# A change to a kernel

A Trainium2 kernel in raw Bass. Each change is traced through the code before it is run; then its result is given, and at the end why.

## The inputs

From the reference program:

~~~python
D_MODEL = 1024
BATCH = 1
SEQ = 1024
DEPTH = 1
DEC_BATCH = 8
DEC_SEQ = 1
PAST_LEN = 8192
PAGE_SIZE = 128
CHUNK = 128
A_HEADS = 8
A_WIDTH = D_MODEL
A_HEAD_DIM = A_WIDTH // A_HEADS
POOL_WINDOWS = (2, 4, 8, 16)
POOL_GROUPS = len(POOL_WINDOWS)
B_WIDTH = D_MODEL // 2
B_GROUP_DIM = B_WIDTH // POOL_GROUPS
B_OUT_GROUP = D_MODEL // POOL_GROUPS
W_MAX = max(POOL_WINDOWS)
POOL_STATE = W_MAX - 1
PROJ_COLS = 2 * A_WIDTH + B_WIDTH + 2 * D_MODEL
N_EXPERT_GROUPS = 4
EXPERTS_PER_GROUP = 8
N_EXPERTS = N_EXPERT_GROUPS * EXPERTS_PER_GROUP
TOP_K_IN_GROUP = 2
D_EXPERT = 128
N_MOD = 6
EPS = 1e-6
kernel_name = "hybrid_chunkgmlp_pool_hmoe_step"
_drawn_inputs = setup_inputs
def setup_inputs(seed: int = 0) -> dict:
    key = jax.random.key(seed)
    ks = jax.random.split(key, 32)
    f32 = jnp.float32
    nrm = lambda k, shape, s: jax.random.normal(k, shape, f32) * s
    gain = lambda k, shape: 1.0 + 0.1 * jax.random.normal(k, shape, f32)
    L = DEPTH
    return {
        "x_prompt": nrm(ks[0], (BATCH, SEQ, D_MODEL), 1.0),
        "x_sample": nrm(ks[1], (DEC_BATCH, DEC_SEQ, D_MODEL), 1.0),
        "c_prompt": nrm(ks[2], (BATCH, D_MODEL), 1.0),
        "c_sample": nrm(ks[3], (DEC_BATCH, D_MODEL), 1.0),
        "state_pool": nrm(ks[4], (L, DEC_BATCH, POOL_STATE, B_WIDTH), 1.0),
        "w_ada": nrm(ks[5], (L, D_MODEL, N_MOD * D_MODEL), 0.3 * D_MODEL ** -0.5),
        "b_ada": nrm(ks[6], (L, N_MOD * D_MODEL), 0.02),
        "g_pre_mix": gain(ks[7], (L, D_MODEL)),
        "g_post_mix": gain(ks[8], (L, D_MODEL)),
        "g_pre_ffn": gain(ks[9], (L, D_MODEL)),
        "g_post_ffn": gain(ks[10], (L, D_MODEL)),
        "w_in": nrm(ks[11], (L, D_MODEL, PROJ_COLS), D_MODEL ** -0.5),
        "ln_v_g": gain(ks[12], (L, A_WIDTH)),
        "ln_v_b": nrm(ks[13], (L, A_WIDTH), 0.02),
        "w_spatial": nrm(ks[14], (L, A_HEADS, CHUNK, CHUNK), CHUNK ** -0.5),
        "b_spatial": gain(ks[15], (L, A_HEADS, CHUNK)),
        "w_pool": nrm(ks[16], (L, POOL_GROUPS, B_GROUP_DIM, B_OUT_GROUP), B_GROUP_DIM ** -0.5),
        "pool_scale": gain(ks[17], (L, D_MODEL)),
        "w_out": nrm(ks[18], (L, D_MODEL, D_MODEL), D_MODEL ** -0.5),
        "w_router_grp": nrm(ks[19], (L, D_MODEL, N_EXPERT_GROUPS), D_MODEL ** -0.5),
        "b_router_grp": nrm(ks[20], (L, N_EXPERT_GROUPS), 0.01),
        "w_router_exp": nrm(ks[21], (L, D_MODEL, N_EXPERTS), D_MODEL ** -0.5),
        "b_router_exp": nrm(ks[22], (L, N_EXPERTS), 0.01),
        "w_exp_gate": nrm(ks[23], (L, N_EXPERTS, D_MODEL, D_EXPERT), D_MODEL ** -0.5),
        "w_exp_up": nrm(ks[24], (L, N_EXPERTS, D_MODEL, D_EXPERT), D_MODEL ** -0.5),
        "w_exp_down": nrm(ks[25], (L, N_EXPERTS, D_EXPERT, D_MODEL), D_EXPERT ** -0.5),
    }
def setup_inputs(seed=0):
    import zlib
    import numpy as np
    out = dict(_drawn_inputs(seed))
    spreads = {}
    factors = {'g_post_ffn': 3.259,
     'ln_v_b': 2.774,
     'b_spatial': 2.685,
     'b_router_grp': 5.039,
     'b_router_exp': 4.071}
    for name, (base, spread) in spreads.items():
        noise = np.random.default_rng([zlib.crc32(name.encode()), seed]).standard_normal(out[name].shape)
        drawn = base * np.exp(spread * noise) if base else spread * noise
        out[name] = __import__('jax').numpy.asarray(drawn.astype(out[name].dtype))
    for name, factor in factors.items():
        out[name] = (out[name] * factor).astype(out[name].dtype)
    return out
~~~

## The kernel

This version passes the check below. Parts that the changes do not touch are left out, as marked.

~~~python
from contextlib import ExitStack
import concourse.bass as bass
from concourse import mybir
F32 = mybir.dt.float32
F32R = mybir.dt.float32r
BF16 = mybir.dt.bfloat16
U32 = mybir.dt.uint32
ALU = mybir.AluOpType
ACT = mybir.ActivationFunctionType
AX_X = mybir.AxisListType.X
P = 128
EPS = 1e-6
PAST_ALL = 1 << 20
def wait(eng, sem, value):
    if isinstance(value, int) and value <= 0:
        return
    eng.wait_ge(sem, value)
def wait_apart(eng, sem, value, passed):
    eng.wait_ge(sem, value)
    eng.sem_inc(passed, 1)
def wait_apart_if(eng, sem, value, passed):
    if isinstance(value, int) and value <= 0:
        return
    wait_apart(eng, sem, value, passed)
def run_steps(eng, step, first, last, loop_from, loop_to, many=2):
    assert (loop_to - loop_from) % many == 0
    for q in range(first, loop_from):
        step(q, q % many, q // many, False)
    with eng.Fori(0, (loop_to - loop_from) // many) as i:
        for s in range(many):
            q0 = loop_from + s
            step(i * many + q0, q0 % many, i + q0 // many, True)
    for q in range(loop_to, last):
        step(q, q % many, q // many, False)
# ... lines 35 to 45 left out
def trunk_step(nc, x_prompt, x_sample, c_prompt, c_sample, state_pool, w_ada, b_ada, g_pre_mix,
# ... lines 47 to 50 left out
    _, SEQ, D = x_prompt.shape
    NS = x_sample.shape[0]
    KD = D // P
    NT = SEQ // P
    TOK = SEQ + NS
    NC = NS + 1
    PRM = NS
    AW = D
# ... lines 59 to 70 left out
    NE = w_exp_gate.shape[1]
    FE = w_exp_gate.shape[3]
# ... lines 73 to 76 left out
    h2_dram = nc.dram_tensor("h2", [TOK, D], F32).ap()
    list_dram = nc.dram_tensor("token_lists", [SLOTS * NE, 2], U32).ap()
    out_dram = nc.dram_tensor("expert_outs", [2 * TOK, D], F32).ap()
    merged_dram = nc.dram_tensor("merged", [KD, P, SEQ], F32).ap()
    with ExitStack() as ctx:
        def sem(name):
# ... lines 83 to 89 stand in the diff
        ident = keep("ident", [P, P], F32)
        vecT = keep("vecT", [P, NMOD + 5 * KD], F32)
        cT = keep("cT", [P, KD, NC], F32)
        modT = keep("modT", [P, NMOD, NC], F32)
        A1T = keep("A1T", [P, KD, NC], F32)
# ... lines 95 to 108 left out
        rowsT = keep("rowsT", [P, 4, KD, NC], F32)
        sel = keep("sel", [NC, P], F32)
# ... lines 111 to 117 left out
        gix = keep("gix", [P, 8], U32)
# ... lines 119 to 123 left out
        eix = keep("eix", [P, 8], U32)
# ... lines 125 to 140 left out
        pos = keep("pos", [P, 2], F32)
        lrow = [keep(f"lrow{i}", [P, 1], U32) for i in range(2)]
        tid = keep("tid", [P, 1], F32)
# ... lines 144 to 150 stand in the diff
        ms2 = keep("ms2", [P, 4], F32)
        rs2 = keep("rs2", [P, 4], F32)
        big = Place(nc, keep.end, END)
        hT_hi = big("hT_hi", [P, KD, TOK], F32R)
        lo_at = big.at
        hT_lo = big("hT_lo", [P, KD, TOK], F32R)
        early = Place(nc, lo_at, big.at)
        adaV = early("adaV", [P, 4, KD, 256], F32)
        v = Place(nc, big.at, END)
        wv_hi = v("wv_hi", [P, KD, AW], F32R)
        wv_lo = v("wv_lo", [P, KD, AW], F32R)
        wv_raw = v("wv_raw", [P, 2, AW], F32)
# ... lines 163 to 171 left out
        c9 = early("c9", [NC, D], F32)
        sc9 = early("sc9", [NC, D], F32)
# ... lines 174 to 179 left out
        dT = f("dT", [P, NG, TOK], F32)
# ... lines 181 to 208 left out
        rws = w("rws", [NC, 4, D], F32)
# ... lines 210 to 225 left out
        RING = 8
        e = Place(nc, ring_at, moe_at)
        wgu = [e(f"wgu{i}", [P, 2, KD, FE], F32) for i in range(RING)]
        wd = [e(f"wd{i}", [P, D], F32) for i in range(RING)]
        e = Place(nc, moe_at, END)
# ... lines 231 to 238 stand in the diff
        f1 = e("f1", [P, 2, D], F32)
        ff = e("ff", [P, 2, D], F32)
        fj = e("fj", [P, D], F32)
        fo = e("fo", [P, 2, D], F32)
        PS = ctx.enter_context(nc.psum_tensor("PS", [P, 8, 512], F32))
# ... lines 244 to 280 left out
        hg_in = sems("hg_in", HG)
        we_in = sems("we_in", RING)
        hg_tr = sem("hg_tr")
        hgT_a = sem("hgT_a")
        hgT_b = sem("hgT_b")
# ... lines 286 to 293 stand in the diff
        o_in = sem("o_in")
        o_gather = sem("o_gather")
        o_pe = sem("o_pe")
        o_act = sem("o_act")
        o_dve = sem("o_dve")
# ... lines 299 to 307 left out
        pool_passed = sem("pool_passed")
        sp_tr = sem("sp_tr")
        vfs_in = sems("vfs_in", 2)
        small_in = sem("small_in")
# ... lines 312 to 330 left out
        w_hi_k = sem("w_hi_k")
        w_lo_k = sem("w_lo_k")
# ... lines 333 to 372 left out
        CH = 256
        CPM = CH // P
        NADA_V = 2 * D // CH
        NADA_F = NMOD // CPM - NADA_V
# ... lines 377 to 390 left out
        def f_over(eng):
            eng.wait_ge(blk_mm, NG + 3 * HD)
            eng.wait_ge(yb_mm, HD + TWO)
            eng.wait_ge(mod_made, NADA_V + HD)
# ... lines 395 to 400 left out
        def _(sp):
            def ada_chunk(n, slot, ring):
                wait(sp, ada_mm, n - 3)
                sp.dma_start(ring[:, slot], w_ada_k[:, :, bass.ds(n * CH, CH)]).then_inc(ada_in[slot], 16)
            def x_tile(q, par, half, looped):
# ... lines 406 to 408 left out
                else:
                    sp.dma_start(xbuf[:, par, :], xp[bass.ds(q - 1, 1)].rearrange("a p d -> p (a d)")
                                 ).then_inc(x_in[par], 16)
            def v_store(q, par, looped):
                wait(sp, v_made, q + 1)
                if not looped and q == 0:
                    sp.dma_start(chunk_v[0, :, 0, :], vg[0:NS, par, :]).then_inc(v_out[par], 16)
# ... lines 416 to 430 stand in the diff
                if looped or q >= 3:
                    v_store(q - 3, 1 - par, looped)
            run_steps(sp, step, 2, NQ + 3, 4, 8)
# ... lines 434 to 443 left out
            for g in range(NG):
                load_block(g, g % 3, bass.ds(WCOL["p"] + g * P, P))
            def f_step(q, par, half, looped):
                for j, part in enumerate(("u", "ga", "gb")):
                    load_block(q * 3 + (NG + j), (NG + j) % 3, bass.ds(q * P + WCOL[part], P))
                sp.wait_ge(mix_mm, q + 1)
                sp.dma_start(vf[:, par], v_dram[:, :, bass.ds(q * P, P)].rearrange("t p c -> p t c")
                             ).then_inc(vf_in[par], 16)
                sp.dma_start(vfs[:, par], chunk_v[0, :, 0, bass.ds(q * P, P)]).then_inc(vfs_in[par], 16)
                sp.wait_ge(yb_mm, q + 1)
                sp.dma_start(wpl[:, par], w_pool[0, bass.ds(half, 1), :, par * P:(par + 1) * P]
                             .rearrange("g c o -> c (g o)")).then_inc(wpl_in[par], 16)
                for a in range(2):
                    ada_chunk(q * 2 + (NADA_V + a), 2 * par + a, adaF)
            run_steps(sp, f_step, 0, HD, 0, HD - 2)
# ... lines 459 to 462 left out
            for k in range(KD):
                wait(sp, w_lo_k, KD + k - 1 if k >= 2 else 0)
                sp.dma_start(wo_raw[:, k % 2, :], w_out[0, k * P:(k + 1) * P, :]).then_inc(w_in_rows[k % 2], 16)
            def load_x(q, par, looped):
# ... lines 467 to 469 left out
                else:
                    sp.dma_start(xw[:, par, :], xp[bass.ds(q - 1, 1)].rearrange("a p d -> p (a d)")
                                 ).then_inc(x_in[par], 16)
            def load_m(q, par, looped):
                wait(sp, ht_lo_made, q + (NQ - 1) if looped or q >= 2 else 0)
                sp.dma_start(mt[:, par], merged_dram[:, :, bass.ds((q - 1) * P, P)]
                             .rearrange("k p t -> p k t")).then_inc(mt_in[par], 16)
            def store_h2(q, par, looped):
                r = rows_of(q, looped)
                sp.wait_ge(h2_made, q + 1)
                dst = h2_dram[SEQ:TOK, :] if r == NS else (
                    h2_dram[0:SEQ, :].rearrange("(t p) d -> t p d", p=P)[bass.ds(q - 1, 1)]
# ... lines 482 to 491 left out
            run_steps(sp, w_step, 0, NQ + 1, 2, 8)
            sp.wait_ge(y_mm, NQ)
            sp.wait_ge(ht_lo_made, 2 * NQ)
            def load_expert(n, s, uses, looped):
                wait(sp, down_mm, n - (RING - 1))
                one = bass.ds(n, 1)
                sp.dma_start(wgu[s][:, 0], w_exp_gate[0, one].rearrange("a (p k) f -> p (a k) f", k=KD)
                             ).then_inc(we_in[s], 16)
                sp.dma_start(wgu[s][:, 1], w_exp_up[0, one].rearrange("a (p k) f -> p (a k) f", k=KD)
# ... lines 501 to 505 left out
            sp.dma_start(lst[:, :], LISTS[0:P, :]).then_inc(lst_in, 16)
            for n in range(1, RING):
                load_expert(n, n, 0, False)
            run_steps(sp, load_expert, RING, NE, RING, NE, RING)
            sp.wait_ge(down_mm, NE)
            sp.wait_ge(cnt_made, 2)
            for par in range(2):
                sp.wait_ge(eo_out[par], ROWS_OUT)
            fullest = sp.value_load(most_u[0:1, 0:1], min_val=0, max_val=TOK)
            with sp.If(fullest > P):
                with sp.Fori(1, NQ) as c:
                    with sp.Fori(0, NE) as x:
                        one = bass.ds(x, 1)
                        sp.dma_start(idx[0][:, :], LISTS[bass.ds(c * P, P), bass.ds(x * 2, 2)]).then_inc(o_in, 16)
                        sp.dma_start(wgu[0][:, 0], w_exp_gate[0, one].rearrange("a (p k) f -> p (a k) f", k=KD)
                                     ).then_inc(o_in, 16)
                        sp.dma_start(wgu[0][:, 1], w_exp_up[0, one].rearrange("a (p k) f -> p (a k) f", k=KD)
# ... lines 523 to 537 left out
            def store_y(q, par, half, looped):
# ... lines 539 to 543 left out
                else:
                    sp.dma_start(y_prompt[0, bass.ds((q - 1) * P, P), :], fo[:, par, :]).then_inc(y_out[par], 16)
            run_steps(sp, store_y, 0, NQ, 1, NQ - 2)
# ... lines 547 to 552 left out
        def _(pool):
            pool.memset(ident[:, :], 0.0).then_inc(consts, 1)
            pool.wait_ge(consts, 1)
            pool.affine_select(out=ident[:, :], in_=ident[:, :], compare_op=ALU.not_equal, fill=1.0,
# ... lines 557 to 576 left out
            def root(n, src, tmp, scale, made, tmp_made, out, out_made):
                wait_apart(pool, made, n + 1, pool_passed)
                pool.tensor_scalar(tmp, src, scale, EPS, ALU.mult, ALU.add).then_inc(tmp_made, 1)
# ... lines 580 to 588 left out
            def keep_h(q, par, looped):
                wait(pool, ht_lo_made, q + 1)
                if not looped and q == 0:
                    for src, dst in ((ht_hi, hT_hi), (ht_lo, hT_lo)):
                        pool.tensor_copy(dst[:, :, SEQ:TOK], src[par][:, :, 0:NS].bitcast(F32)).then_inc(hT_kept, 1)
                else:
                    at = bass.ds((q - 1) * P, P)
# ... lines 596 to 606 left out
            run_steps(pool, step, 0, NQ + 2, 4, 8)
# ... lines 608 to 611 left out
            def f_step(q, par, half, looped):
                pool.wait_ge(mg_made, q + 1)
                pool.dma_start(merged_dram[bass.ds(q, 1)].rearrange("a p t -> p (a t)"),
                               mg[:, par, :]).then_inc(mg_out[par], 16)
            run_steps(pool, f_step, 0, HD, 0, HD - 2)
# ... lines 617 to 624 left out
            def scatter(q, looped):
                r = rows_of(q, looped)
                wait_apart(pool, slot_made, q + 1, pool_passed)
                for k in range(2):
                    pool.indirect_dma_start(list_dram, bass.IndirectOffsetOnAxis(lrow[k][0:r, :], 0),
# ... lines 630 to 637 left out
            run_steps(pool, w_step, 0, NQ + 3, 4, 8)
# ... lines 639 to 641 left out
            for t in hg:
                z = pool.memset(t[:, :], 0.0)
            z.then_inc(hg_zero, 1)
# ... lines 645 to 672 stand in the diff
            for par in range(2):
                pool.wait_ge(eo_out[par], ROWS_OUT)
            fullest = pool.value_load(most_u[0:1, 0:1], min_val=0, max_val=TOK)
            with pool.If(fullest > P):
                with pool.Fori(1, NQ) as c:
                    with pool.Fori(0, NE) as x:
                        m = (c - 1) * NE + x
                        wait_apart(pool, o_in, m * 64 + 64, pool_passed)
# ... lines 681 to 687 stand in the diff
                        wait_apart(pool, o_out, m * 16 + 16, pool_passed)
            def f_root(q, par, looped):
                r = rows_of(q, looped)
                root(q + 2 * NQ, ss[0:r, par:par + 1], ms[0:r, par:par + 1], 1.0 / D, sum_made, sum_mean,
                     rstd[0:r, par:par + 1], sum_root)
# ... lines 693 to 700 stand in the diff
                act.dma_start(vecs[VEC[n]:VEC[n] + KD, :], g.rearrange("o (k p) -> (o k) p", p=P)
                              ).then_inc(vec_in, 16)
            act.wait_ge(consts, 3)
# ... lines 704 to 712 left out
            act.wait_ge(small_in, 32)
            act.activation(sc9[:, :], c9[:, :], ACT.Silu).then_inc(c_silu, 1)
            def x_norm(q, par, half, looped):
                rows = NS if not looped and q == 0 else P
                wait(act, x_in[par], half * 16 + 16)
                wait(act, xT_made, q)
                act.activation(xn[0:rows, :], xbuf[0:rows, par, :], ACT.Square,
                               accum_out=ss[0:rows, par:par + 1]).then_inc(sum_made, 1)
                wait(act, sum_root, q + 1)
                act.activation(xn[0:rows, :], xbuf[0:rows, par, :], ACT.Copy,
                               scale=rstd[0:rows, par:par + 1]).then_inc(x_normed, 1)
# ... lines 724 to 729 left out
            def v_gelu_of(q, par, half, looped):
                rows = NS if not looped and q == 0 else P
                wait(act, v_mm, q + 1)
                wait(act, v_out[par], half * 16)
# ... lines 734 to 743 stand in the diff
                if looped or q < NQ:
                    h_high(q, par, looped)
                if looped or 1 <= q < NQ - 1:
                    x_norm(q + 1, 1 - par, half + par, looped)
            run_steps(act, step, 0, NQ + 2, 4, 8)
# ... lines 749 to 777 left out
            run_steps(act, f_step, 0, HD, 0, HD - 2)
# ... lines 779 to 786 left out
            for k in range(KD):
                act.wait_ge(w_in_rows[k % 2], 16 * (KD // 2 + k // 2 + 1))
                act.activation(wo_hi[:, k, :], wo_raw[:, k % 2, :], ACT.Copy).then_inc(w_hi_k, 1)
# ... lines 790 to 797 left out
            def y_square(q, par, looped):
                r = rows_of(q, looped)
                wait_apart(act, y_mm, q + 1, passed)
                act.activation(x2[0:r, bass.ds(q, 1), :].rearrange("p a d -> p (a d)"), banks(2 * par, 2)[0:r, :],
                               ACT.Square, accum_out=ss2[0:r, par:par + 1]).then_inc(sum_made, 1)
            def x2_square(q, par, half, looped):
# ... lines 804 to 807 left out
                act.activation(h2[0:r, par, :], x2[0:r, bass.ds(q, 1), :].rearrange("p a d -> p (a d)"),
# ... lines 809 to 834 left out
            run_steps(act, w_step, 0, NQ + 3, 4, 8)
            act.wait_ge(lg_mm, NQ)
            def turned_b(n, s):
                par = s % 2
                act.wait_ge(hg_tr, n + 1)
                wait(act, gu_mm, n - 1)
                act.activation(hgT[par][:, 4:8, :].rearrange("p k n -> p (k n)"), PS[:, 1, :], ACT.Copy
                               ).then_inc(hgT_b, 1)
            def store_e(n, s, uses):
                par = s % 2
                act.wait_ge(down_mm, n + 1)
                wait(act, eo_out[par], uses * 16)
# ... lines 847 to 858 stand in the diff
            run_steps(act, e_step, 0, NE + 1, RING, NE - RING, RING)
            act.wait_ge(cnt_made, 2)
            fullest = act.value_load(most_u[0:1, 0:1], min_val=0, max_val=TOK)
# ... lines 862 to 869 stand in the diff
                wait_apart_if(act, f_made, q - 1, passed)
                act.activation(f1[0:r, par, :], yg[0:r, par, 0, :], ACT.Copy, scale=wts[0:r, bass.ds(q, 1), 0]
                               ).then_inc(f1_made, 1)
# ... lines 873 to 880 left out
            run_steps(act, end_step, 0, NQ, 2, 8)
        @block.vector
        def _(dve):
            dve.wait_ge(pre_tr, KD)
            dve.tensor_copy(cT[:, :, :].rearrange("p k n -> p (k n)"), PS[:, 6, 0:KD * NC]).then_inc(pre_cp, 1)
            dve.wait_ge(pre_tr, KD + 1)
            dve.tensor_copy(vecT[:, :], PS[:, 7, 0:NV]).then_inc(pre_cp, 1)
            def mod_chunks(n, many, bank):
                dve.wait_ge(ada_mm, n + many)
                rows = many * CPM
                at = bass.ds(n * CPM, rows)
                dve.tensor_tensor(modT[:, at, :],
                                  PS[:, bank, 0:rows * NC].rearrange("p (m n) -> p m n", n=NC),
# ... lines 894 to 901 stand in the diff
                                     .to_broadcast([P, KD, NC]), ALU.add, ALU.mult).then_inc(prep_made, 1)
            dve.tensor_scalar(psh[:, :], vecT[:, VEC["pool_scale"]:VEC["pool_scale"] + KD], 0.5, None,
                              ALU.mult).then_inc(prep_made, 1)
            dve.wait_ge(later_in, LATER)
            dve.wait_ge(consts, 2)
            dve.tensor_tensor(w00d[:, :, :], w00[:, :].unsqueeze(2).to_broadcast([NS, HD, NS]),
# ... lines 908 to 917 stand in the diff
                cols = NS if sample else P
                sl = slice(0, NS) if sample else slice(PRM, PRM + 1)
# ... lines 920 to 922 left out
                dve.tensor_tensor(h[:, :, 0:cols], ps, A1T[:, :, sl].to_broadcast([P, KD, cols]), ALU.mult
# ... lines 924 to 928 left out
            def h_low(q, par, looped):
                cols = NS if not looped and q == 0 else P
                wait(dve, ht_hi_made, q + 1)
                dve.tensor_tensor(ht_lo[par][:, :, 0:cols], h[:, :, 0:cols],
                                  ht_hi[par][:, :, 0:cols].bitcast(F32), ALU.subtract).then_inc(ht_lo_made, 1)
# ... lines 934 to 941 left out
            def v_norm(q, par, looped):
# ... lines 943 to 945 left out
                dve.tensor_scalar(t, t, mv[0:rows, 0:1], vr[0:rows, :], ALU.subtract, ALU.mult
                                  ).then_inc(v_step, 1)
                dve.wait_ge(v_step, q * 2 + 1)
                dve.tensor_tensor(t, t, lng[0:rows, :], ALU.mult).then_inc(v_step, 1)
# ... lines 950 to 961 left out
            run_steps(dve, step, 0, NQ + 2, 4, 8)
# ... lines 963 to 970 left out
            def low(n, slot, hslot):
                dve.wait_ge(w_hi_made, n + 1)
                dve.tensor_tensor(w_lo[hslot][:, :, :], wraw[:, slot], w_hi[hslot][:, :, :].bitcast(F32),
                                  ALU.subtract).then_inc(w_lo_made, 1)
# ... lines 975 to 980 left out
            def pool_group(g):
# ... lines 982 to 993 left out
                link(dve.scalar_tensor_tensor(dst, at[:, 16:], 1.0 / w, src[:, 16:], ALU.mult, ALU.subtract))
                link(dve.tensor_tensor(fix[:, 0:w], at[:, 16:16 + w], invc[:, 0:w], ALU.mult))
                dve.tensor_tensor(dT[:, g, 0:w], fix[:, 0:w], src[:, 16:16 + w], ALU.subtract
# ... lines 997 to 1031 left out
            def f_step(q, par, half, looped):
# ... lines 1033 to 1056 left out
                dve.scalar_tensor_tensor(mg[:, par, :], yb1[:, :], psh[:, bass.ds(q, 1)], m0[:, :],
                                         ALU.mult, ALU.add).then_inc(mg_made, 1)
# ... lines 1059 to 1075 left out
            dve.wait_ge(mod_made, NADA_V + HD)
# ... lines 1077 to 1079 left out
            dve.tensor_tensor(rowsT[:, 3], modT[:, 5 * KD:6 * KD, :], g_["post_ffn"], ALU.mult).then_inc(rowsT_made, 1)
            f_over(dve)
            for a in range(4):
                dve.wait_ge(rows_tr, a + 1)
                dve.tensor_copy(rws[:, a, :], banks(2 * a, 2)[0:NC, :]).then_inc(rows_made, 1)
# ... lines 1085 to 1091 left out
            for k in range(KD):
                dve.wait_ge(w_hi_k, KD + k + 1)
                dve.tensor_tensor(wo_lo[:, k, :], wo_raw[:, k % 2, :], wo_hi[:, k, :].bitcast(F32),
                                  ALU.subtract).then_inc(w_lo_k, 1)
            def m_low(q, par, looped):
# ... lines 1097 to 1101 left out
                dve.tensor_tensor(mt_lo[par][:, :, 0:cols], src, mt_hi[par][:, :, 0:cols].bitcast(F32),
                                  ALU.subtract).then_inc(ht_lo_made, 1)
# ... lines 1104 to 1109 left out
            def residual(q, par, half, looped):
# ... lines 1111 to 1113 left out
                dve.scalar_tensor_tensor(yt[0:r, :], banks(2 * par, 2)[0:r, :], rs2[0:r, par:par + 1], g1,
                                         ALU.mult, ALU.mult).then_inc(y_scaled, 1)
# ... lines 1116 to 1118 left out
            def modulate(q, par, looped):
# ... lines 1120 to 1126 left out
                dve.scalar_tensor_tensor(out, turned(x2_at(q, r)), rs2[0:r, 2 + par:3 + par], a2,
                                         ALU.mult, ALU.mult).then_inc(h2_scaled, 1)
# ... lines 1129 to 1139 left out
            def route_of(q, looped):
# ... lines 1141 to 1149 left out
                link(dve.tensor_tensor(t32[0:r, :].rearrange("p (g e) -> p g e", e=EPG),
                                       lg[0:r, 8:NL].rearrange("p (g e) -> p g e", e=EPG),
                                       ohg[0:r, :].unsqueeze(2).to_broadcast([r, NGR, EPG]), ALU.mult))
# ... lines 1153 to 1156 left out
                link(dve.tensor_scalar(ngm[0:r, :], gtop[0:r, 0:1], -1.0, None, ALU.mult))
                link(dve.tensor_tensor(dm[0:r, :], etop[0:r, 1:2], etop[0:r, 0:1], ALU.subtract))
                link(dve.tensor_tensor(oh12[0:r, :, :], iota8[0:r, :].unsqueeze(1).to_broadcast([r, 2, 8]),
                                       ei[0:r, :].unsqueeze(2).to_broadcast([r, 2, 8]), ALU.is_equal))
                for j in range(2):
                    x = dve.tensor_tensor(m12[0:r, j, :].rearrange("p (g e) -> p g e", e=EPG),
                                          ohg[0:r, :].unsqueeze(2).to_broadcast([r, NGR, EPG]),
                                          oh12[0:r, j, :].unsqueeze(1).to_broadcast([r, NGR, EPG]), ALU.mult)
# ... lines 1165 to 1167 left out
                dve.scalar_tensor_tensor(eid[0:r, :], gid[0:r, :].to_broadcast([r, 2]), float(EPG), ei[0:r, :],
                                         ALU.mult, ALU.add).then_inc(eid_made, 1)
            def weights_of(q, looped):
# ... lines 1171 to 1177 left out
                dve.tensor_tensor(wts[0:r, bass.ds(q, 1), 0], rw[0:r, :], pg[0:r, :], ALU.mult).then_inc(route, 1)
                wait_apart(dve, route, q * RC + 16, passed)
                dve.tensor_tensor(wts[0:r, bass.ds(q, 1), 1], wts[0:r, bass.ds(q, 1), 0], e12[0:r, :], ALU.mult
                                  ).then_inc(wts_made, 1)
            def slots_of(q, looped):
                r = rows_of(q, looped)
                wait_apart(dve, pos_mm, q + 1, passed)
                dve.tensor_tensor(mp[0:r, :, :], PS[0:r, 7, 0:NE].unsqueeze(1).to_broadcast([r, 2, NE]),
                                  m12[0:r, :, :], ALU.mult).then_inc(mp_made, 1)
# ... lines 1187 to 1191 left out
                for j in range(2):
                    dve.tensor_scalar(tidu[0:r, j, 1:2], tid[0:r, :], 2.0, float(j), ALU.mult, ALU.add)
                dve.tensor_reduce(pos[0:r, :], mp[0:r, :, :], AX_X, ALU.add).then_inc(slot_step, 1)
                wait_apart(dve, slot_step, q * SC + 1, passed)
                for j in range(2):
                    z = dve.scalar_tensor_tensor(lrow[j][0:r, :], pos[0:r, j:j + 1], float(NE), eid[0:r, j:j + 1],
                                                 ALU.mult, ALU.add)
# ... lines 1199 to 1217 left out
            run_steps(dve, w_step, 0, NQ + 3, 4, 8)
# ... lines 1219 to 1222 left out
            def turned_a(n, s):
                par = s % 2
                dve.wait_ge(hg_tr, n + 1)
                wait(dve, gu_mm, n - 1)
# ... lines 1227 to 1241 stand in the diff
            with dve.If(fullest > P):
# ... lines 1243 to 1257 stand in the diff
                g2 = rws[0:NS, 3, :] if r == NS else G2b[:, :]
                dve.wait_ge(f1_made, q + 1)
                dve.wait_ge(x_in[par], half * 16 + (2 * X_IN[par] + 16))
                wait(dve, f_scaled, q - 1)
                dve.scalar_tensor_tensor(ff[0:r, par, :], yg[0:r, par, 1, :], wts[0:r, bass.ds(q, 1), 1],
                                         f1[0:r, par, :], ALU.mult, ALU.add).then_inc(f_made, 1)
                dve.wait_ge(sum_root, q + (2 * NQ + 1))
                wait(dve, y_out[par], half * 16)
                dve.scalar_tensor_tensor(fo[0:r, par, :], ff[0:r, par, :], rstd[0:r, par:par + 1], g2,
                                         ALU.mult, ALU.mult).then_inc(f_scaled, 1)
                dve.wait_ge(f_scaled, q + 1)
                dve.tensor_tensor(fo[0:r, par, :], fo[0:r, par, :], x2_at(q, r), ALU.add).then_inc(fo_made, 1)
            run_steps(dve, end_step, 0, NQ, 2, 8)
        @block.tensor
        def _(pe):
            pe.wait_ge(consts, 2)
            pe.wait_ge(c_silu, 1)
            for k in range(KD):
                pe.transpose(PS[:, 6, k * NC:(k + 1) * NC], sc9[:, k * P:(k + 1) * P], ident[0:NC, 0:NC]
                             ).then_inc(pre_tr, 1)
            pe.wait_ge(vec_in, 16 * 6)
            pe.transpose(PS[:, 7, 0:NV], vecs[:, :], ident[0:NV, 0:NV]).then_inc(pre_tr, 1)
            def ada_chunk(slot, ring, uses, bank, col):
                pe.wait_ge(ada_in[slot], uses * 16 + 16)
                for m in range(CPM):
                    at = col + m * NC
                    for k in range(KD):
                        mm = pe.matmul(PS[:, bank, at:at + NC], ring[:, slot, k, m * P:(m + 1) * P],
                                       cT[:, k, :], start=(k == 0), stop=(k == KD - 1))
                mm.then_inc(ada_mm, 1)
            def x_turn(q, looped):
# ... lines 1289 to 1291 left out
                for k in range(KD):
                    mm = pe.transpose(banks(0, 2)[:, k * rows:(k + 1) * rows], xn[0:rows, k * P:(k + 1) * P],
                                      ident[0:rows, 0:rows])
                mm.then_inc(xT_made, 1)
            def v_of(q, par, looped):
# ... lines 1297 to 1299 left out
                for half in range(2):
# ... lines 1301 to 1303 left out
                    for k in range(KD):
                        for a, b in ((ht_hi, wv_hi), (ht_hi, wv_lo), (ht_lo, wv_hi)):
# ... lines 1306 to 1310 left out
            for n in range(NADA_V):
                wait(pe, mod_made, n - 3)
                ada_chunk(n % 4, adaV, n // 4, 2 + n % 4, 0)
            x_turn(0, False)
            pe.wait_ge(w_lo_k, KD)
# ... lines 1316 to 1319 left out
            run_steps(pe, step, 1, NQ + 1, 2, 8)
            pe.wait_ge(fc_in, 48)
            pe.wait_ge(v_gelu, NQ)
            for g in range(NG):
                mm = pe.transpose(PS[:, 4, g * NS * PST:(g + 1) * NS * PST], spr[:, g * P:(g + 1) * P],
                                  ident[0:NS * PST, 0:NS * PST])
            mm.then_inc(sp_tr, 1)
            pe.wait_ge(ws_masked, 1)
            for b, bank in ((0, 5), (1, 7)):
                for j in range(4):
                    mm = pe.transpose(PS[:, bank, j * P:(j + 1) * P], ws[:, 4 * b + j, :], ident[:, :])
                mm.then_inc(ws_tr, 1)
            def project(n, hslot, region, smp_at):
                pe.wait_ge(w_lo_made, n + 1)
                for k in range(KD):
                    for j, (a, b) in enumerate(((w_hi, hT_hi), (w_hi, hT_lo), (w_lo, hT_hi))):
# ... lines 1336 to 1339 left out
                        mm = pe.matmul(PS[:, S_BANK, smp_at], a[hslot][:, k, :], b[:, k, SEQ:TOK],
# ... lines 1341 to 1350 left out
            for g in range(NG):
                mm = pe.transpose(PS[0:PST, 4, g * P:(g + 1) * P], ptail[:, g, :], ident[:, :])
            mm.then_inc(tail_tr, 1)
            for g in range(NG):
                mm = pe.transpose(PS[0:NS, 5, g * P:(g + 1) * P], psm[:, g, :], ident[:, :])
# ... lines 1356 to 1363 left out
            def f_step(q, par, half, looped):
# ... lines 1365 to 1371 left out
                for t in range(NT):
                    pe.matmul(banks(REGION["mix"], 2)[:, t * P:(t + 1) * P], vf[:, par, t, :],
                              wsT[:, bass.ds(q, 1), :].rearrange("p a i -> p (a i)"), start=True, stop=True)
                pe.matmul(PS[:, S_BANK, bass.ds(q * NS + SMP["mix"] * KD * NS, NS)], vfs[:, par, :],
                          w00d[:, bass.ds(q, 1), :].rearrange("p a i -> p (a i)"), start=True, stop=True
# ... lines 1377 to 1381 left out
                for j in range(2):
                    pe.matmul(PS[:, REGION["yb"] + j, :], wpl[:, par, :],
                              dT[:, bass.ds(half, 1), j * 512:(j + 1) * 512].rearrange("p a n -> p (a n)"),
                              start=True, stop=True)
                pe.matmul(PS[:, S_BANK, bass.ds(q * NS + SMP["yb"] * KD * NS, NS)], wpl[:, par, :],
                          dT[:, bass.ds(half, 1), SEQ:TOK].rearrange("p a n -> p (a n)"),
                          start=True, stop=True).then_inc(yb_mm, 1)
                pe.wait_ge(mod_made, q + NADA_V)
                for a in range(2):
                    ada_chunk(2 * par + a, adaF, half + NADA_V // 4, MOD_BANK, a * CPM * NC)
            run_steps(pe, f_step, 0, HD, 0, HD - 2)
# ... lines 1393 to 1396 left out
            for a in range(4):
                for k in range(KD):
                    mm = pe.transpose(banks(2 * a, 2)[0:NC, k * P:(k + 1) * P], rowsT[:, a, k, :], ident[:, :])
# ... lines 1400 to 1407 left out
            def y_half(q, par, half, looped):
                r = rows_of(q, looped)
                n = 0
                for k in range(KD):
                    if half == 0 and not looped and q == 0:
                        pe.wait_ge(w_lo_k, KD + k + 1)
# ... lines 1414 to 1418 left out
            def h2_turn(q, par, looped):
# ... lines 1420 to 1422 left out
                for k in range(KD):
                    mm = pe.transpose(banks(4, 2)[:, k * r:(k + 1) * r], h2[0:r, par, k * P:(k + 1) * P],
                                      ident[0:r, 0:r])
# ... lines 1426 to 1458 left out
            run_steps(pe, w_step, 0, NQ + 3, 4, 8)
# ... lines 1460 to 1462 left out
            def turn_in(n, s, uses):
                par = s % HG
                pe.wait_ge(hg_in[par], uses * 16 + 16)
                wait(pe, hgT_a, n)
                wait(pe, hgT_b, n)
# ... lines 1468 to 1476 stand in the diff
                                   start=True, stop=True)
                mm.then_inc(down_mm, 1)
            def e_step(n, s, oct_, looped):
                par = s % 2
                if looped or n < NE:
                    pe.wait_ge(hgT_a, n + 1)
# ... lines 1483 to 1500 stand in the diff
            pe.wait_ge(ysb_made, NE)
            fullest = pe.value_load(most_u[0:1, 0:1], min_val=0, max_val=TOK)
            with pe.If(fullest > P):
                with pe.Fori(1, NQ) as c:
                    with pe.Fori(0, NE) as x:
                        m = (c - 1) * NE + x
                        pe.wait_ge(o_gather, m * 16 + 16)
                        for k in range(KD):
# ... lines 1509 to 1523 stand in the diff
                        mm.then_inc(o_pe, 1)
_INS = ["x_prompt", "x_sample", "c_prompt", "c_sample", "state_pool", "w_ada", "b_ada", "g_pre_mix",
# ... lines 1526 to 1548 left out
~~~

## The check

Each version is built for the chip and then run in the instruction-level simulator with its race detector on. The run must end, and the outputs must be finite and agree with the reference within bounds. A version can fail by a data race, a semaphore race, a deadlock, NaN or inf, wrong values, a read of memory that it has not written, or a refusal by the build. The simulator fills memory that was never written with NaN and refuses most reads of bytes that still belong to an earlier tile.

## Change 1, to the kernel above

~~~diff
--- before.py
+++ after.py
@@ -83,7 +83,7 @@
             return ctx.enter_context(nc.semaphore(name))
         def sems(name, n):
             return [sem(f"{name}{i}") for i in range(n)]
-        HG = 4
+        HG, IX = 4, 8
         BASE = (nc.sbuf_base + 31) // 32 * 32
         END = nc.sbuf_usable_end // 32 * 32
         keep = Place(nc, BASE, BASE + 14336)
@@ -144,7 +144,7 @@
         tidu = keep("tidu", [P, 2, 2], U32)
         none_u = keep("none_u", [P, NQ * NE * 2], U32)
         lst = keep("lst", [P, NE, 2], U32)
-        idx = [keep(f"idx{i}", [P, 2], U32) for i in range(HG)]
+        idx = [keep(f"idx{i}", [P, 2], U32) for i in range(IX)]
         most = keep("most", [P, 1], F32)
         most_u = keep("most_u", [P, 1], U32)
         ss2 = keep("ss2", [P, 4], F32)
@@ -231,8 +231,7 @@
         hg = [e(f"hg{i}", [P, D], F32) for i in range(HG)]
         hgT = [e(f"hgT{i}", [P, KD, P], F32) for i in range(2)]
         ysb = e("ysb", [P, 2, D], F32)
-        sil = e("sil", [P, 2, FE], F32)
-        actv = e("actv", [P, 2, FE], F32)
+        sil = e("sil", [P, 2, P], F32)
         actT = e("actT", [P, 2, P], F32)
         e = Place(nc, ring_at, moe_at)
         yg = e("yg", [P, 2, 2, D], F32)
@@ -286,8 +285,6 @@
         gu_mm = sem("gu_mm")
         silu_made = sem("silu_made")
         act_made = sem("act_made")
-        act_tr = sem("act_tr")
-        actT_made = sem("actT_made")
         down_mm = sem("down_mm")
         ysb_made = sem("ysb_made")
         eo_out = sems("eo_out", 2)
@@ -416,15 +413,17 @@
                 else:
                     sp.dma_start(v_dram[bass.ds(q - 1, 1)].rearrange("a p d -> p (a d)"),
                                  vg[:, par, :]).then_inc(v_out[par], 16)
+            sp.dma_start(c9[0:NS, :], c_sample).then_inc(small_in, 16)
+            sp.dma_start(c9[NS:NC, :], c_prompt).then_inc(small_in, 16)
             for n in range(4):
                 ada_chunk(n, n % 4, adaV)
             x_tile(0, 0, 0, False)
             x_tile(1, 1, 0, False)
-            for n in range(4, NADA_V):
-                ada_chunk(n, n % 4, adaV)
             for k in range(KD):
                 wait(sp, w_lo_k, k - 1)
                 sp.dma_start(wv_raw[:, k % 2, :], w_in_k[:, k, AW:2 * AW]).then_inc(w_in_rows[k % 2], 16)
+                if k % 2:
+                    ada_chunk(4 + k // 2, k // 2, adaV)
             def step(q, par, half, looped):
                 if looped or q < NQ:
                     x_tile(q, par, half, looped)
@@ -645,28 +644,26 @@
             pool.wait_ge(hg_zero, 1)
             pool.wait_ge(lst_in, 16)
             def gather(n, s, oct_):
-                par = s % HG
-                if not isinstance(n, int) or n >= HG:
-                    wait_apart(pool, eo_out[s % 2], (n // 2 - (HG // 2 - 1)) * 16 if isinstance(n, int)
-                               else oct_ * (16 * RING // 2) + 16 * (s // 2 - (HG // 2 - 1)), pool_passed)
-                pool.tensor_copy(idx[par][:, :], lst[:, bass.ds(n, 1), :].rearrange("p a b -> p (a b)")
+                wait_apart_if(pool, eo_out[s % 2], oct_ * (16 * RING // 2) + 16 * (s // 2 - (IX // 2 - 1)), pool_passed)
+                pool.tensor_copy(idx[s % IX][:, :], lst[:, bass.ds(n, 1), :].rearrange("p a b -> p (a b)")
                                  ).then_inc(idx_made, 1)
                 wait_apart_if(pool, hg_tr, n - (HG - 1), pool_passed)
                 wait_apart(pool, idx_made, n + 1, pool_passed)
-                pool.indirect_dma_start(hg[par][:, :], None, h2_dram,
-                                        bass.IndirectOffsetOnAxis(idx[par][:, 0:1], 0),
-                                        bounds_check=TOK - 1, oob_is_err=False).then_inc(hg_in[par], 16)
+                pool.indirect_dma_start(hg[s % HG][:, :], None, h2_dram,
+                                        bass.IndirectOffsetOnAxis(idx[s % IX][:, 0:1], 0),
+                                        bounds_check=TOK - 1, oob_is_err=False).then_inc(hg_in[s % HG], 16)
             def answer(n, s):
                 wait_apart(pool, ysb_made, n + 1, pool_passed)
-                pool.indirect_dma_start(out_dram, bass.IndirectOffsetOnAxis(idx[s % HG][:, 1:2], 0),
+                pool.indirect_dma_start(out_dram, bass.IndirectOffsetOnAxis(idx[s % IX][:, 1:2], 0),
                                         ysb[:, s % 2, :], None,
                                         bounds_check=2 * TOK - 1, oob_is_err=False).then_inc(eo_out[s % 2], 16)
+            LAG = 4
             def e_step(n, s, oct_, looped):
                 if looped or n < NE:
                     gather(n, s, oct_)
-                if looped or n >= 2:
-                    answer(n - 2, s + RING - 2)
-            run_steps(pool, e_step, 0, NE + 2, RING, NE, RING)
+                if looped or n >= LAG:
+                    answer(n - LAG, s + RING - LAG)
+            run_steps(pool, e_step, 0, NE + LAG, RING, NE, RING)
             pool.wait_ge(cnt_made, 2)
             for j in range(HG):
                 pool.wait_ge(hg_in[j], 16 * (NE // HG))
@@ -681,7 +678,7 @@
                         pool.indirect_dma_start(hg[0][:, :], None, h2_dram,
                                                 bass.IndirectOffsetOnAxis(idx[0][:, 0:1], 0),
                                                 bounds_check=TOK - 1, oob_is_err=False).then_inc(o_gather, 16)
-                        wait_apart(pool, o_dve, m * 4 + 4, pool_passed)
+                        wait_apart(pool, o_dve, m * 3 + 3, pool_passed)
                         pool.indirect_dma_start(out_dram, bass.IndirectOffsetOnAxis(idx[0][:, 1:2], 0),
                                                 ysb[:, 0, :], None,
                                                 bounds_check=2 * TOK - 1, oob_is_err=False).then_inc(o_out, 16)
@@ -693,8 +690,6 @@
             run_steps(pool, lambda q, par, half, looped: f_root(q, par, looped), 0, NQ, 1, NQ)
         @block.scalar
         def _(act):
-            act.dma_start(c9[0:NS, :], c_sample).then_inc(small_in, 16)
-            act.dma_start(c9[NS:NC, :], c_prompt).then_inc(small_in, 16)
             act.dma_start(vecs[0:NMOD, :], b_ada.rearrange("o (m p) -> (o m) p", p=P)).then_inc(vec_in, 16)
             for n, g in (("pre_mix", g_pre_mix), ("post_mix", g_post_mix), ("pre_ffn", g_pre_ffn),
                          ("post_ffn", g_post_ffn), ("pool_scale", pool_scale)):
@@ -734,10 +729,10 @@
                 act.activation(vg[0:rows, par, :], banks(2 + 2 * par, 2)[0:rows, :], ACT.Gelu_apprx_tanh
                                ).then_inc(v_gelu, 1)
             x_norm(0, 0, 0, False)
-            x_norm(1, 1, 0, False)
             for k in range(KD):
                 act.wait_ge(w_in_rows[k % 2], 16 * (k // 2 + 1))
                 act.activation(wv_hi[:, k, :], wv_raw[:, k % 2, :], ACT.Copy).then_inc(w_hi_k, 1)
+            x_norm(1, 1, 0, False)
             def step(q, par, half, looped):
                 if looped or q >= 2:
                     v_gelu_of(q - 2, par, half - 1, looped)
@@ -847,12 +842,12 @@
                 act.activation(ysb[:, par, :], banks(5, 2), ACT.Copy).then_inc(ysb_made, 1)
             def e_step(n, s, oct_, looped):
                 par = s % 2
+                if looped or n + 1 < NE:
+                    turned_b(n + 1, s + 1)
                 if looped or n < NE:
                     act.wait_ge(gu_mm, n + 1)
                     wait(act, act_made, n - 1)
-                    act.activation(sil[:, par, :], PS[:, 2 + par, 0:FE], ACT.Silu).then_inc(silu_made, 1)
-                if looped or n + 1 < NE:
-                    turned_b(n + 1, s + 1)
+                    act.activation(sil[:, par, :], PS[:, 2 + par, 0:P], ACT.Silu).then_inc(silu_made, 1)
                 if looped or n >= 1:
                     store_e(n - 1, s + 1, oct_ * (RING // 2) + (s - 1) // 2)
             turned_b(0, 0)
@@ -862,8 +857,8 @@
             with act.If(fullest > P):
                 with act.Fori(1, NQ) as c:
                     with act.Fori(0, NE) as x:
-                        act.wait_ge(o_pe, ((c - 1) * NE + x) * 4 + 2)
-                        act.activation(sil[:, 0, :], PS[:, 2, 0:FE], ACT.Silu).then_inc(o_act, 1)
+                        act.wait_ge(o_pe, ((c - 1) * NE + x) * 3 + 2)
+                        act.activation(sil[:, 0, :], PS[:, 2, 0:P], ACT.Silu).then_inc(o_act, 1)
             def f1_of(q, par, half, looped):
                 r = rows_of(q, looped)
                 wait_apart(act, x_in[par], half * 16 + (2 * X_IN[par] + 16), passed)
@@ -894,8 +889,11 @@
                                   vecT[:, at].unsqueeze(2).to_broadcast([P, rows, NC]), ALU.add
                                   ).then_inc(mod_made, 1)
             dve.wait_ge(pre_cp, 2)
-            for n in range(NADA_V):
-                mod_chunks(n, 1, 2 + n % 4)
+            for k in range(KD):
+                dve.wait_ge(w_hi_k, k + 1)
+                dve.tensor_tensor(wv_lo[:, k, :], wv_raw[:, k % 2, :], wv_hi[:, k, :].bitcast(F32),
+                                  ALU.subtract).then_inc(w_lo_k, 1)
+                mod_chunks(k, 1, 2 + k % 4)
             dve.wait_ge(mod_made, NADA_V)
             dve.scalar_tensor_tensor(A1T[:, :, :], modT[:, KD:2 * KD, :], 1.0,
                                      vecT[:, VEC["pre_mix"]:VEC["pre_mix"] + KD].unsqueeze(2)
@@ -908,10 +906,6 @@
                               ident[0:NS, 0:NS].unsqueeze(1).to_broadcast([NS, HD, NS]), ALU.mult
                               ).then_inc(prep_made, 1)
             dve.reciprocal(invc[:, :], inv_n[:, :]).then_inc(prep_made, 1)
-            for k in range(KD):
-                dve.wait_ge(w_hi_k, k + 1)
-                dve.tensor_tensor(wv_lo[:, k, :], wv_raw[:, k % 2, :], wv_hi[:, k, :].bitcast(F32),
-                                  ALU.subtract).then_inc(w_lo_k, 1)
             dve.wait_ge(prep_made, 1)
             def h_of(q, par, looped):
                 sample = not looped and q == 0
@@ -1227,15 +1221,12 @@
                 dve.tensor_copy(hgT[par][:, 0:4, :].rearrange("p k n -> p (k n)"), PS[:, 0, :]).then_inc(hgT_a, 1)
             def e_step(n, s, oct_, looped):
                 par = s % 2
-                dve.wait_ge(silu_made, n + 1)
-                wait(dve, act_tr, n - 1)
-                dve.tensor_tensor(actv[:, par, :], PS[:, 2 + par, FE:2 * FE], sil[:, par, :], ALU.mult
-                                  ).then_inc(act_made, 1)
                 if looped or n + 1 < NE:
                     turned_a(n + 1, s + 1)
-                dve.wait_ge(act_tr, n + 1)
+                dve.wait_ge(silu_made, n + 1)
                 wait(dve, down_mm, n - 1)
-                dve.tensor_copy(actT[:, par, :], PS[:, 4, 0:P]).then_inc(actT_made, 1)
+                dve.tensor_tensor(actT[:, par, :], PS[:, 2 + par, P:2 * P], sil[:, par, :], ALU.mult
+                                  ).then_inc(act_made, 1)
             turned_a(0, 0)
             run_steps(dve, e_step, 0, NE, RING, NE - RING, RING)
             fullest = dve.value_load(most_u[0:1, 0:1], min_val=0, max_val=TOK)
@@ -1243,15 +1234,13 @@
                 with dve.Fori(1, NQ) as c:
                     with dve.Fori(0, NE) as x:
                         m = (c - 1) * NE + x
-                        dve.wait_ge(o_pe, m * 4 + 1)
+                        dve.wait_ge(o_pe, m * 3 + 1)
                         dve.tensor_copy(hgT[0][:, :, :].rearrange("p k n -> p (k n)"), banks(0, 2)
                                         ).then_inc(o_dve, 1)
                         dve.wait_ge(o_act, m + 1)
-                        dve.tensor_tensor(actv[:, 0, :], PS[:, 2, FE:2 * FE], sil[:, 0, :], ALU.mult
+                        dve.tensor_tensor(actT[:, 0, :], PS[:, 2, P:2 * P], sil[:, 0, :], ALU.mult
                                           ).then_inc(o_dve, 1)
-                        dve.wait_ge(o_pe, m * 4 + 3)
-                        dve.tensor_copy(actT[:, 0, :], PS[:, 4, 0:P]).then_inc(o_dve, 1)
-                        dve.wait_ge(o_pe, m * 4 + 4)
+                        dve.wait_ge(o_pe, m * 3 + 3)
                         dve.tensor_copy(ysb[:, 0, :], banks(5, 2)).then_inc(o_dve, 1)
             def end_step(q, par, half, looped):
                 r = rows_of(q, looped)
@@ -1468,9 +1457,15 @@
                 for k in range(KD):
                     mm = pe.transpose(banks(0, 2)[:, k * P:(k + 1) * P], hg[par][:, k * P:(k + 1) * P], ident[:, :])
                 mm.then_inc(hg_tr, 1)
+            def gate_up(hgt, wgu_, bank):
+                for j in range(2):
+                    for k in range(KD):
+                        mm = pe.matmul(PS[:, bank, j * P:(j + 1) * P], wgu_[:, j, k, :], hgt[:, k, :],
+                                       start=(k == 0), stop=(k == KD - 1))
+                return mm
             def down(n, s):
                 par, slot = s % 2, s % RING
-                pe.wait_ge(actT_made, n + 1)
+                pe.wait_ge(act_made, n + 1)
                 wait(pe, ysb_made, n)
                 for half in range(2):
                     mm = pe.matmul(PS[:, 5 + half, :], actT[:, par, :], wd[slot][:, half * 512:(half + 1) * 512],
@@ -1483,18 +1478,11 @@
                     pe.wait_ge(hgT_b, n + 1)
                     pe.wait_ge(we_in[s], oct_ * 48 + 48)
                     wait(pe, act_made, n - 1)
-                    for k in range(KD):
-                        mm = pe.matmul(PS[:, 2 + par, 0:2 * FE], hgT[par][:, k, :], wgu[s][:, :, k, :],
-                                       start=(k == 0), stop=(k == KD - 1))
-                    mm.then_inc(gu_mm, 1)
+                    gate_up(hgT[par], wgu[s], 2 + par).then_inc(gu_mm, 1)
                 if looped or n + 1 < NE:
                     turn_in(n + 1, s + 1, oct_ * (RING // HG) + (s + 1) // HG)
                 if looped or n >= 1:
                     down(n - 1, (s - 1) % RING)
-                if looped or n < NE:
-                    pe.wait_ge(act_made, n + 1)
-                    wait(pe, actT_made, n)
-                    pe.transpose(PS[:, 4, 0:P], actv[:, par, :], ident[:, :]).then_inc(act_tr, 1)
             turn_in(0, 0, 0)
             run_steps(pe, e_step, 0, NE + 1, RING, NE - RING, RING)
             pe.wait_ge(cnt_made, 2)
@@ -1509,15 +1497,10 @@
                             mm = pe.transpose(banks(0, 2)[:, k * P:(k + 1) * P], hg[0][:, k * P:(k + 1) * P],
                                               ident[:, :])
                         mm.then_inc(o_pe, 1)
-                        pe.wait_ge(o_dve, m * 4 + 1)
+                        pe.wait_ge(o_dve, m * 3 + 1)
                         pe.wait_ge(o_in, m * 64 + 64)
-                        for k in range(KD):
-                            mm = pe.matmul(PS[:, 2, 0:2 * FE], hgT[0][:, k, :], wgu[0][:, :, k, :],
-                                           start=(k == 0), stop=(k == KD - 1))
-                        mm.then_inc(o_pe, 1)
-                        pe.wait_ge(o_dve, m * 4 + 2)
-                        pe.transpose(PS[:, 4, 0:P], actv[:, 0, :], ident[:, :]).then_inc(o_pe, 1)
-                        pe.wait_ge(o_dve, m * 4 + 3)
+                        gate_up(hgT[0], wgu[0], 2).then_inc(o_pe, 1)
+                        pe.wait_ge(o_dve, m * 3 + 2)
                         for half in range(2):
                             mm = pe.matmul(PS[:, 5 + half, :], actT[:, 0, :], wd[0][:, half * 512:(half + 1) * 512],
                                            start=True, stop=True)
~~~

### Trace

1. Hunks in order.
 - `HG, IX = 4, 8`; `idx` grows from 4 to 8 tiles of `[P, 2]` U32.
 - `sil` becomes `[P, 2, P]`; `actv`, `act_tr` and `actT_made` go.
 - SP takes over the `c9` loads (`small_in`) and interleaves ada chunks 4..7 with the `wv_raw` rows.
 - Pool: `gather`/`answer` index `idx[s % IX]`, and answers lag by 4.
 - Overflow path: counts per step go from 4 to 3 on `o_pe` and `o_dve`.
 - ACT: `x_norm(1)` moves behind the `wv_hi` loop; `turned_b` moves ahead of the Silu.
 - DVE: the `wv_lo` loop merges with `mod_chunks`; `actT` is written straight from the product.
 - PE: `gate_up` makes transposed gate and up in bank 2+par; the bank 4 transpose goes.

2. Space. FE is `D_EXPERT` = 128 = P, so `sil` keeps its 1024 bytes per partition, and dropping `actv` frees 1024. `idx` adds 4 × 8 = 32 bytes of data, or 128 if each tile is padded to 32. The 14336-byte `keep` total cannot be formed, since many of its lines are left out; the growth is small.

3. `c9`. Are both halves written before the Silu? SP issues both with `small_in` +16 each, and ACT has `act.wait_ge(small_in, 32)`. Only the full 32 proves both landed, and SP waits on nothing printed before them. Closed.

4. SP's new start. NADA_V = 2048/256 = 8. Odd k = 1, 3, 5, 7 give n = 4, 5, 6, 7 in slots 0, 1, 2, 3, which equals n % 4. Each waits `ada_mm >= n - 3` = 1, 2, 3, 4, so the slot's earlier chunk has been consumed.

5. Does the start-up deadlock? SP at k=0,1 has no `w_lo_k` wait; at k=1 chunk 4 needs `ada_mm` 1, which PE gives from chunk 0 after `c_silu` and `vec_in`. DVE at k emits `wv_lo` (w_lo_k = k+1) and then waits `ada_mm >= k+1`. For k=3, `mod_chunks(3)` needs only chunk 3, loaded up front. For k=5, chunk 5 was issued at SP's k=3, which needed `w_lo_k` 2 and `ada_mm` 2. For k=7, SP needs `w_lo_k` 6, produced by DVE before `mod_chunks(5)`, and `ada_mm` 4. PE's n=7 needs `mod_made` 4, made in DVE's k=3. No edge points forward.

6. ACT's order. `x_norm(1)` waits `xT_made` 1. PE's `x_turn(0)` follows all eight chunks, and those now need the `w_hi_k` steps through DVE. With `x_norm(1)` behind the `wv_hi` loop, ACT supplies all eight `w_hi_k` first. Had it stayed in front, ACT would wait for PE, PE for `mod_made`, and DVE for `w_hi_k`; the move breaks that ring. `x_norm(0)` depends on Pool's first root, which needs `sum_made` 1, given by ACT itself.

7. A wait that lost meaning: `pe.wait_ge(w_lo_k, KD)` once implied every `mod_chunks` had read banks 2 to 5; now `w_lo_k` = 8 comes before `mod_chunks(7)` reads bank 5. Can `v_of` write bank 4 or 5 too early? `v_of` multiplies `ht_hi`/`ht_lo`, made from `h`, which uses `A1T`, and DVE has `dve.wait_ge(mod_made, NADA_V)` before `A1T`. The operand wait inside `v_of` is in left-out lines, but unchanged code needs it for its data, and that dependency lies behind all eight reads. `x_turn(0)` uses bank 0 only.

8. `gate_up` mathematics. lhsT `wgu_[:, j, k, :]` is [128, FE], rhs `hgt[:, k, :]` is [128, 128 tokens], so the result is [FE, tokens]. The k pairing matches the old matmul. The product is therefore already act transposed, and `down` contracts FE against `wd`. Both operands are F32 in SBUF, and 256 fp32 columns fit a bank.

9. Two accumulation groups in one bank: does j=1's `start` spoil j=0? The Trainium skill's PSUM page says `first_mm` clears bits, not data. The j=0 group has ended after k=7, so nothing more adds to it. Both halves survive to be read.

10. Buffers in the expert loop. PE `gate_up(n)` waits `act_made >= n-1`: product n-2, the last reader of bank 2+par, is done, and Silu n-2 came before that. DVE reads the same bank only after `silu_made >= n+1`, so ACT and DVE do not collide there. `sil[par]` is rewritten after `act_made >= n-1`; `actT[par]` after `down_mm >= n-1`. `down(n)` waits `act_made >= n+1`. The removed `act_tr` and `actT_made` waits guarded `actv` and bank 4, both unused now. The DVE product has one PSUM input and one SBUF input, which is legal.

11. Progress. PE step 0: `gate_up(0)`, `turn_in(1)` giving `hg_tr` 2. ACT and DVE then turn block 1, Silu 0 and product 0 follow. PE step 1: `gate_up(1)`, `turn_in(2)`, and `down(0)` on `act_made` 1. In a middle trip, n=10, `turned_b(11)` needs `hg_tr` 12 and `gu_mm` 10; PE gives both in steps 10 and 9 and needs `act_made` 9 for `gate_up(10)`, already granted by DVE step 8. Last, n=32: only `down(31)` and `store_e(31)`. Closed.

12. Pool's ring. Gather n overwrites `idx[n % 8]`, last read by answer n-8. For n=8: `1*64 + 16*(0-3)` = 16 on `eo_out[0]`, the completion of answer 0. For n=15: 64 + 0 = 64 on `eo_out[1]`, four odd answers 1, 3, 5, 7. For s=0..7 in the first eight the value is at most 0 and skipped. At step n answers up to n-5 have been issued, so n-8 is among them.

13. Does the lag of 4 block ACT? `store_e(e)` waits for answer e-2, issued in Pool step e+2 after gather(e+2), which needs `hg_tr >= e-1` and answer e-6; all earlier work. Consecutive answers on one `eo_out` cannot overlap, because `store_e(e)` waits out answer e-2. Tail steps 32..35 issue answers 28..31 with slots (s+4) % 8 = 4..7.

14. `hg` still turns over by 4: `hg_tr >= n-3` means turn n-4 is done. The final `hg_in` count 16*(32/4) = 128 stands.

15. Overflow path. PE increments `o_pe` three times per m, DVE `o_dve` three times; the waits on `o_pe` are m*3+1 and +3 in DVE and +2 in ACT, those on `o_dve` are m*3+1 and +2 in PE, and Pool waits m*3+3. SP's end of that loop is left out; a stale count there cannot be judged. With a mean of 64 rows per expert the branch seems unlikely to be taken.

16. Weighing: no fault was found in the printed lines. The riskiest change is the weakened `w_lo_k` wait before `v_of`, closed by `dve.wait_ge(mod_made, NADA_V)` ahead of `A1T`. Next is the `idx` reuse, closed by the `eo_out` wait in `gather`. The forecast is a pass, with doubt left for hidden lines and the `keep` total.

Verdict before the run: it passes the check (chance of passing: 84 in 100).

### Result

The version passed the check.

## Why change 1 passed

A near version deadlocked:

~~~text
DeadlockException: Deadlock detected!
simulate(): machine quiescent with 57 timeline(s) still parked — deadlock:
  core 0 I-1578: parked on SemWait { wait: SyncWait { sync_type: semaphore, id: 195, ant_name: Some("xT_made"), wait_mode: sem_ge_imm, wait_value: Some(1), wait_reg: None }, receive_overhead_ns: 8 }
  core 0 I-235: parked on SemWait { wait: SyncWait { sync_type: semaphore, id: 204, ant_name: Some("w_lo_k"), wait_mode: sem_ge_imm, wait_value: Some(1), wait_reg: None }, receive_overhead_ns: 0 }
[cut]
~~~

From that version to this one:

~~~diff
--- before.py
+++ after.py
@@ -730,8 +730,8 @@
                                ).then_inc(v_gelu, 1)
             x_norm(0, 0, 0, False)
-            x_norm(1, 1, 0, False)
             for k in range(KD):
                 act.wait_ge(w_in_rows[k % 2], 16 * (k // 2 + 1))
                 act.activation(wv_hi[:, k, :], wv_raw[:, k % 2, :], ACT.Copy).then_inc(w_hi_k, 1)
+            x_norm(1, 1, 0, False)
             def step(q, par, half, looped):
                 if looped or q >= 2:
@@ -890,6 +890,9 @@
                                   ).then_inc(mod_made, 1)
             dve.wait_ge(pre_cp, 2)
-            for n in range(NADA_V):
-                mod_chunks(n, 1, 2 + n % 4)
+            for k in range(KD):
+                dve.wait_ge(w_hi_k, k + 1)
+                dve.tensor_tensor(wv_lo[:, k, :], wv_raw[:, k % 2, :], wv_hi[:, k, :].bitcast(F32),
+                                  ALU.subtract).then_inc(w_lo_k, 1)
+                mod_chunks(k, 1, 2 + k % 4)
             dve.wait_ge(mod_made, NADA_V)
             dve.scalar_tensor_tensor(A1T[:, :, :], modT[:, KD:2 * KD, :], 1.0,
@@ -904,8 +907,4 @@
                               ).then_inc(prep_made, 1)
             dve.reciprocal(invc[:, :], inv_n[:, :]).then_inc(prep_made, 1)
-            for k in range(KD):
-                dve.wait_ge(w_hi_k, k + 1)
-                dve.tensor_tensor(wv_lo[:, k, :], wv_raw[:, k % 2, :], wv_hi[:, k, :].bitcast(F32),
-                                  ALU.subtract).then_inc(w_lo_k, 1)
             dve.wait_ge(prep_made, 1)
             def h_of(q, par, looped):
~~~

The riskiest place is the start-up order. SP now issues `ada_chunk(4 + k // 2, k // 2, adaV)` behind `wait(sp, w_lo_k, k - 1)`, so chunk 5, at k=3, needs `w_lo_k` 2.

In the near version DVE ran all eight `mod_chunks` before any `wv_lo` row. `mod_chunks(5)` needs `ada_mm` 6, hence chunk 5, hence a `w_lo_k` that DVE had not yet made. SP likely stopped at k=2, which fits I-235, `w_lo_k` with value 1. PE then never finished its eight chunks, `x_turn(0)` behind them never ran, and ACT likely stopped in `x_norm(1, 1, 0, False)`, which fits I-1578, `xT_made` with value 1. ACT's `wv_hi` loop stood behind that call, so it gave no `w_hi_k` either.

Two moves open the rings. DVE now makes row k's `w_lo_k` before `mod_chunks(k, 1, 2 + k % 4)`. ACT runs the whole `wv_hi` loop before `x_norm(1)`. By the code each move alone would still hang (not run): without the ACT move DVE's first `w_hi_k` wait is never met; without the DVE move chunk 5 never loads. The rule comes from the code: each queue runs its waits in order, so no wait may depend on an increment behind it.

On a chip. No chip run of this version is shown, and a pass in the simulator leaves that open.

The trace in hindsight. The forecast was right. Steps 5 and 6 decided it: step 5 checks that each SP chunk needs only earlier `w_lo_k` counts, and step 6 names the ring that the merged DVE loop would make with `x_norm(1)` left in front. The near version's own ring was another: SP waited for `w_lo_k`, DVE for `ada_mm` and PE for chunk 5, with ACT held behind PE. Step 5 does not say that the old DVE order would itself hang.

Step 10 is false in "The removed `act_tr` and `actT_made` waits guarded `actv` and bank 4": `pe.wait_ge(actT_made, n + 1)` in `down` also ordered the read of `actT`, a job now done by `act_made`.

The pass settles step 2's open `keep` total for this build. Step 7 rested on `v_of`'s left-out operand wait; the run met no race there. Step 15 rested on SP's left-out loop end and a guess that the branch is not taken; the pass does not show whether it ran.

To carry over. When loads are interleaved into a loop that waits on a consumer's count, check that the consumer can reach that count before it needs those loads, and that every engine feeding the count is not first waiting on work queued behind the same loads.
